# A change to a kernel

A Trainium2 kernel in Tile for eight cores. Each change is traced through the code before it is run; then its result is given, and at the end why.

## The inputs

From the reference program:

~~~python
D_MODEL = 1024
BATCH = 1
SEQ = 1024
DEPTH = 1
CHUNK = 64
N_MEM = 256
HGRN_HEADS = 4
HGRN_DK = 128
HGRN_DV = 128
HGRN_QK = HGRN_HEADS * HGRN_DK
HGRN_WIDTH = HGRN_HEADS * HGRN_DV
SB_HEADS = 8
SB_HEAD_DIM = 64
SB_WIDTH = SB_HEADS * SB_HEAD_DIM
SB_BLOCK = 128
XATTN_HEADS = 4
XATTN_HEAD_DIM = D_MODEL // XATTN_HEADS
D_FF = ((8 * D_MODEL // 3 + 255) // 256) * 256
EPS = 1e-6
IN_SIZES = (HGRN_QK, HGRN_QK, HGRN_WIDTH, HGRN_WIDTH, SB_WIDTH, SB_WIDTH, SB_WIDTH)
IN_OFFSETS = tuple(int(v) for v in np.cumsum(IN_SIZES)[:-1])
D_IN = int(sum(IN_SIZES))
kernel_name = 'hybrid_hgrn2_stickbreaking_xattn_block'
_drawn_inputs = setup_float32
def setup_float32(seed: int = 0) -> dict:
    key = jax.random.key(0)
    ks = jax.random.split(key, 20)
    def w(k, shape, fan_in):
        return jax.random.normal(k, shape, jnp.float32) * fan_in ** -0.5
    def gain(k, shape):
        return 1.0 + 0.02 * jax.random.normal(k, shape, jnp.float32)
    return dict(
        x=jax.random.normal(ks[0], (BATCH, SEQ, D_MODEL), jnp.float32),
        mem=jax.random.normal(ks[1], (BATCH, N_MEM, D_MODEL), jnp.float32),
        g_mix=gain(ks[2], (DEPTH, D_MODEL)),
        w_in=w(ks[3], (DEPTH, D_MODEL, D_IN), D_MODEL),
        lb_table=0.5 * jax.random.normal(ks[4], (DEPTH + 1, HGRN_QK), jnp.float32),
        g_hgrn=gain(ks[5], (DEPTH, HGRN_WIDTH)),
        w_gate=w(ks[6], (DEPTH, D_MODEL, 2 * D_MODEL), D_MODEL),
        w_proj_a=w(ks[7], (DEPTH, HGRN_WIDTH, D_MODEL), HGRN_WIDTH),
        w_proj_b=w(ks[8], (DEPTH, SB_WIDTH, D_MODEL), SB_WIDTH),
        w_out=w(ks[9], (DEPTH, D_MODEL, D_MODEL), D_MODEL),
        g_xattn=gain(ks[10], (DEPTH, D_MODEL)),
        g_mem=gain(ks[11], (DEPTH, D_MODEL)),
        w_xq=w(ks[12], (DEPTH, D_MODEL, D_MODEL), D_MODEL),
        w_xkv=w(ks[13], (DEPTH, D_MODEL, 2 * D_MODEL), D_MODEL),
        w_xo=w(ks[14], (DEPTH, D_MODEL, D_MODEL), D_MODEL),
        g_ffn=gain(ks[15], (DEPTH, D_MODEL)),
        w_ffn_in=w(ks[16], (DEPTH, D_MODEL, 2 * D_FF), D_MODEL),
        w_ffn_out=w(ks[17], (DEPTH, D_FF, D_MODEL), D_FF),
        g_final=gain(ks[18], (D_MODEL,)),
    )
def setup_float32(seed=0):
    import zlib
    import numpy as np
    out = dict(_drawn_inputs(seed))
    spreads = {}
    factors = {'g_mix': 4.231,
     'lb_table': 2.915,
     'g_hgrn': 8.0,
     'g_xattn': 8.0,
     'g_mem': 8.0,
     'g_ffn': 14.431,
     'g_final': 8.453}
    for name, (base, spread) in spreads.items():
        noise = np.random.default_rng([zlib.crc32(name.encode()), seed]).standard_normal(out[name].shape)
        drawn = base * np.exp(spread * noise) if base else spread * noise
        out[name] = __import__('jax').numpy.asarray(drawn.astype(out[name].dtype))
    for name, factor in factors.items():
        out[name] = (out[name] * factor).astype(out[name].dtype)
    return out
def setup_inputs():
    return {k: jnp.asarray(v).astype(jnp.bfloat16) for k, v in setup_float32(0).items()}
~~~

## The kernel

This version passes the check below. Parts that the changes do not touch are left out, as marked.

~~~python
import numpy as np
import ml_dtypes
from concourse import mybir
import concourse.bass as bass
from concourse.libnrt import PhysicalAddress, get_dma_mask_from_physical, logical_to_physical_core_id
BF = mybir.dt.bfloat16
HF = mybir.dt.float16
F32 = mybir.dt.float32
U16 = mybir.dt.uint16
AF = mybir.ActivationFunctionType
ALU = mybir.AluOpType
AX = mybir.AxisListType
RG = [list(range(8))]
EPS = 1e-6
CORES = ("core_a", "core_b", "hbm")
def input_shard_spec():
    return {"w_gate": (None, None, CORES)}
def _consts():
    i = np.arange(128)
    eye = (i[:, None] == i[None, :]).astype(np.float32)
    later = -(i[:, None] >= i[None, :]).astype(np.float32)
    neg = -np.ones((128, 128), np.float32)
    pos = np.ones((128, 128), np.float32)
    strict = (i[:, None] < i[None, :]).astype(np.float32)
    fill = np.where(strict > 0, 0.0, -60000.0)
    cb = np.concatenate([eye, later, neg, pos, strict, fill], axis=1).astype(np.float16)
    ib = eye.astype(ml_dtypes.bfloat16)
    masks = []
    for m in (64, 32, 16, 8, 4, 2, 1):
        s, t = i[:, None], i[None, :]
        masks.append((s // (2 * m) == t // (2 * m)) & (s % (2 * m) < m) & (t % (2 * m) >= m))
    masks.append(i[:, None] == i[None, :])
    cm = np.concatenate(masks, axis=1).astype(np.uint16)
    return cb, cm, ib
def kernel(tc, ins, outs):
    nc = tc.nc
    sync_dep = mybir.DependencyInfo(mybir.DependencyClass.Sync, mybir.DependencyReason.DATA)
    order_dep = mybir.DependencyInfo(mybir.DependencyClass.NoSync, mybir.DependencyReason.DATA)
    V, S, G, T = nc.vector, nc.scalar, nc.gpsimd, nc.tensor
    pid = nc.partition_id()
    half = pid // 4
    head = pid % 4
    cb_np, cm_np, ib_np = _consts()
    cb_d = nc.inline_tensor(cb_np, name="cb_table")
    cm_d = nc.inline_tensor(cm_np, name="cm_table")
    ib_d = nc.inline_tensor(ib_np, name="ib_table")
    window = []
    def load(out, in_, eng=None, depth=4):
        d = (eng or nc.sync).dma_start(out=out, in_=in_)
        if len(window) >= depth:
            tc.add_manual_dep(d.ins, window[-depth].ins.name, sync_dep, reason="prefetch window")
        window.append(d)
        return d
    def after(a, b):
        tc.add_manual_dep(a.ins, b.ins.name, order_dep, reason="order")
        return a
    with (
        tc.sbuf_pool(name="wts", bufs=1) as wp,
        tc.sbuf_pool(name="keep", bufs=1) as kp,
        tc.psum_pool(name="ps", bufs=3) as pp,
        tc.psum_pool(name="pz", bufs=5) as pq,
    ):
        rot = tc.sbuf_pool(name="rot", bufs=2)
        rp = rot.__enter__()
        def bank():
            return pp.tile([128, 512], F32, name="bank", tag="bank")
        def zbank():
            return pq.tile([128, 512], F32, name="zbank", tag="z")
        tables = []
        def table(*prev):
            t = S.preload_act_table_set("natural_log_exp_and_others")
            for p in prev:
                after(t, p)
            tables.append(t)
        def after_table(a):
            return after(a, tables[-1])
        table()
        def at(name, shape, dt, off):
            return wp.tile(shape, dt, name=name, offset=off)
        def c4(ap):
            return ap.rearrange("p (c t) -> p c t", t=128)
        x_sb = []
        xin = ins["x"][0]
        wi = ins["w_in"][0].rearrange("(k p) n -> p k n", p=128)
        def load_x(j):
            t = at("x%d" % j, [128, 1024], BF, 2048 * j)
            load(t[:], xin[j * 128:(j + 1) * 128, :], depth=8)
            x_sb.append(t)
        def load_rows(w, nm, step):
            v = ins[nm][0].rearrange("(k p) n -> p k n", p=128)
            for k in range(0, v.shape[1], step):
                load(w[:, k:k + step, :], v[:, k:k + step, :])
        cb = kp.tile([128, 768], HF, name="cb")
        ident, later, neg, _, strict, fill = (cb[:, i * 128:(i + 1) * 128] for i in range(6))
        idb = kp.tile([128, 128], BF, name="idb")
        gr = kp.tile([34, 128], BF, name="gr")
        nc.scalar.dma_start(out=idb[:], in_=ib_d[:])
        load_x(0)
        for i, nm in enumerate(("g_mix", "g_xattn", "g_mem", "g_ffn")):
            nc.scalar.dma_start(out=gr[8 * i:8 * i + 8, :], in_=ins[nm][0].rearrange("(k p) -> k p", p=128))
        nc.scalar.dma_start(out=gr[32:34, :], in_=ins["lb_table"][:, bass.ds(nc.scalar.partition_id() % 4 * 128, 128)])
        for j in range(1, 4):
            load_x(j)
        ws = at("ws", [128, 8, 192], BF, 32768)
        for i in range(3):
            load(ws[:, :, i * 64:(i + 1) * 64], wi[:, :, bass.ds(pid * 64 + (2048 + 512 * i), 64)], depth=8)
        for j in range(4, 8):
            load_x(j)
        nc.sync.dma_start(out=cb[:], in_=cb_d[:])
        wh = [at("wh%d" % i, [128, 8, 128], BF, 38912 + 2048 * i) for i in range(4)]
        mem_sb = at("mem_sb", [128, 2, 1024], BF, 63488)
        w_kv = at("w_kv", [128, 8, 2, 128], BF, 67584)
        for i, c0 in enumerate((512, 0, 1536, 1024)):
            load(wh[i][:], wi[:, :, bass.ds(head * 128 + c0, 128)])
        wg = at("wg", [128, 8, 256], BF, 55296)
        load(wg[:], ins["w_gate"][0].rearrange("(k p) n -> p k n", p=128))
        ghb = kp.tile([128, 128], BF, name="ghb")
        load(ghb[:], ins["g_hgrn"][0:1, bass.ds(head * 128, 128)].to_broadcast([128, 128]))
        cm = kp.tile([128, 1024], U16, name="cm")
        load(cm[:], cm_d[:])
        load(mem_sb[:], ins["mem"][0].rearrange("(a p) d -> p a d", p=128))
        wkv_v = ins["w_xkv"][0].rearrange("(k p) (b n) -> p k b n", p=128, b=2)
        for b in range(2):
            load(w_kv[:, :, b, :], wkv_v[:, :, b, bass.ds(pid * 128, 128)])
        x_own = kp.tile([128, 1024], BF, name="x_own", tag="t2")
        load(x_own[:], xin[bass.ds(pid * 128, 128), :])
        w_pa = at("w_pa", [128, 4, 1024], BF, 122880)
        w_pb = at("w_pb", [128, 4, 1024], BF, 131072)
        load_rows(w_pa, "w_proj_a", 1)
        load_rows(w_pb, "w_proj_b", 1)
        eps = kp.tile([128, 1], F32, name="eps")
        V.memset(eps[:], EPS)
        ones32 = kp.tile([128, 128], F32, name="ones32")
        V.memset(ones32[:], 1.0)
        pos_t = kp.tile([128, 128], HF, name="pos_t")
        V.memset(pos_t[:], 1.0)
        pos = pos_t[:]
        zo = kp.tile([128, 2], F32, name="zo")
        V.memset(zo[:, 0:1], 0.0)
        V.memset(zo[:, 1:2], 1.0)
        jm = kp.tile([128, 1], F32, name="jm")
        V.tensor_copy(jm[:], zo[:, bass.ds(half, 1)])
        ss = kp.tile([128, 10], F32, name="ss")
        rs = kp.tile([128, 10], F32, name="rs")
        V.memset(ss[:], 0.0)
        gain = kp.tile([128, 34], F32, name="gain")
        g_mix, g_xat, g_mem, g_ffn = (gain[:, 8 * i:8 * i + 8] for i in range(4))
        lbm = kp.tile([128, 1], F32, name="lbm")
        lbe = kp.tile([128, 2], F32, name="lbe")
        lbs = kp.tile([128, 1], F32, name="lbs")
        lb2 = kp.tile([128, 2], F32, name="lb2")
        nom = kp.tile([128, 1], F32, name="nom")
        gx16 = kp.tile([128, 8], F32, name="gx16")
        rs_own = kp.tile([128, 4], F32, name="rs_own")
        lb0, lb1 = lb2[:, 0:1], lb2[:, 1:2]
        def exchange(dst, src, pattern, repeat=False, stream=None):
            with tc.collective(replica_groups=RG, shared_outs=[dst], sems=1, stream=stream) as cc:
                (recv,) = cc.sems
                kw = {"repeat": pattern} if repeat else {"rearrange": pattern}
                inc = cc.remote_dma_broadcast_einops(dst, src, remote_sem=recv, **kw)
                cc.wait_inc(recv, inc, acquire=[dst])
        A2A = "R p S f -> S p R f"
        ALL = "R p f -> S p R f"
        hT = at("hT", [128, 8, 1024], BF, 16384)
        ws2 = at("ws2", [128, 8, 192], HF, 35840)
        wh2 = [at("wh2_%d" % i, [128, 8, 128], HF, 47104 + 2048 * i) for i in range(4)]
        wg2 = at("wg2", [128, 8, 256], HF, 59392)
# ... lines 168 to 170 left out
        vv = at("vv", [128, 8, 64], HF, 76288)
        def scaled(dst, src, eng, g=None):
            g = g_mix if g is None else g
            eng.tensor_tensor(dst, src, g.unsqueeze(2).to_broadcast(list(dst.shape)), op=ALU.mult)
        def turn(j):
            for g2 in range(2):
                tp = (pp if g2 else pq).tile([128, 4, 128], BF, name="tp", tag="bank" if g2 else "z")
                for k in range(4):
                    T.transpose(tp[:, k, :], x_sb[j][:, (g2 * 4 + k) * 128:(g2 * 4 + k + 1) * 128], idb[:])
                dst = hT[:, g2 * 4:g2 * 4 + 4, j * 128:(j + 1) * 128]
                if g2 == 0:
                    V.tensor_copy(dst, tp[:])
                else:
                    S.activation(dst, tp[:], AF.Copy)
        gram = [None, None]
        def squares(j):
            if j >= 4:
                sq = rp.tile([128, 1024], BF, name="sq", tag="hx")
                S.activation(sq[:], x_sb[j][:], AF.Square, accum_out=ss[:, j:j + 1])
                return
            if j % 4 == 0:
                gram[j // 4] = pp.tile([128, 4, 128], F32, name="gram", tag="bank")
            g_ = gram[j // 4][:, j % 4, :]
            t = slice(j * 128, j * 128 + 128)
            for k in range(8):
                T.matmul(g_, hT[:, k, t], hT[:, k, t], start=(k == 0), stop=(k == 7))
            gd = rp.tile([128, 128], F32, name="gd", tag="sqc")
            V.scalar_tensor_tensor(gd[:], g_, 1.0, idb[:], op0=ALU.mult, op1=ALU.mult, accum_out=ss[:, j:j + 1])
        dgs = {}
        def rs_a(h4):
            c = slice(h4 * 4, h4 * 4 + 4)
            after_table(S.activation(rs[:, c], ss[:, c], AF.Ln, scale=1.0 / 1024, bias=eps[:]))
            r_ = S.activation(rs[:, c], rs[:, c], AF.Exp, scale=-0.5)
            dgs[h4] = rp.tile([128, 4, 128], HF, name="dg", tag="ma")
            V.tensor_tensor(dgs[h4][:], idb[:].unsqueeze(1).to_broadcast([128, 4, 128]),
                            rs[:, c].unsqueeze(2).to_broadcast([128, 4, 128]), op=ALU.mult)
            return r_
        def rs_b(h4):
            rb = bank()
            T.matmul(rb[:], pos, dgs[h4][:].rearrange("p a t -> p (a t)"), start=True, stop=True)
            S.activation(rsb[:, h4 * 512:h4 * 512 + 512], rb[:], AF.Copy)
        def sb_qk(hf):
            c = slice(hf * 512, hf * 512 + 512)
            qk = zbank()
            for k in range(8):
                T.matmul(qk[:], ws2[:, k, 0:128], hT[:, k, c], start=(k == 0), stop=(k == 7))
            return qk
        def qk_out(hf, qk):
            c = slice(hf * 512, hf * 512 + 512)
            V.scalar_tensor_tensor(qT[:, c], qk[0:64, :], 0.125, rsb[0:64, c], op0=ALU.mult, op1=ALU.mult)
            V.tensor_tensor(kT[:, c], qk[64:128, :], rsb[64:128, c], op=ALU.mult)
        def sb_v(hf):
            vb = zbank()
            for j in range(4):
                for k in range(8):
                    T.matmul(vb[:, j * 64:(j + 1) * 64], hT[:, k, (hf * 4 + j) * 128:(hf * 4 + j + 1) * 128],
                             ws2[:, k, 128:192], start=(k == 0), stop=(k == 7))
            return vb
        def v_out(hf, vb):
            V.tensor_tensor(vv[:, hf * 4:hf * 4 + 4, :], vb[:, 0:256].rearrange("p (j d) -> p j d", d=64),
                            rs[:, hf * 4:hf * 4 + 4].unsqueeze(2).to_broadcast([128, 4, 64]), op=ALU.mult)
        snd_g = kp.tile([128, 8, 2, 128], HF, name="snd_g", tag="x2")
        gbs = {}
        def gates(hf, i):
            gb = gbs[hf, i] = bank()
            for k in range(8):
                T.matmul(gb[:], wg2[:, k, i * 128:(i + 1) * 128], hT[:, k, hf * 512:hf * 512 + 512],
                         start=(k == 0), stop=(k == 7))
        def gates_out(hf, i):
            S.activation(snd_g[:, hf * 4:hf * 4 + 4, i, :], c4(gbs[hf, i][:]), AF.Copy)
        EN = mybir.EngineType
        hand = tc.manual_schedule(engines={EN.PE, EN.Activation, EN.DVE})
        hand.__enter__()
        turn(0)
        turn(1)
        turn(2)
        squares(0)
        turn(3)
        squares(1)
        gp = pq.tile([128, 34], BF, name="gp", tag="z")
        T.transpose(gp[:], gr[:], idb[0:34, 0:34])
        V.tensor_copy(gain[:], gp[:])
        scaled(ws2[:, 0:4, :], ws[:, 0:4, :], G, g_mix[:, 0:4])
        squares(2)
        scaled(ws2[:, 4:8, :], ws[:, 4:8, :], V, g_mix[:, 4:8])
        squares(3)
        rs_a(0)
        qk0 = sb_qk(0)
        squares(4)
        rs_b(0)
        turn(4)
        squares(5)
        vb0 = sb_v(0)
        turn(5)
        qk_out(0, qk0)
        squares(6)
        turn(6)
        squares(7)
        v_out(0, vb0)
        turn(7)
        last_rs = rs_a(1)
        scaled(wh2[0][:], wh[0][:], G)
        qk1 = sb_qk(1)
        rs_b(1)
        vb1 = sb_v(1)
        qk_out(1, qk1)
        V.tensor_tensor(lbm[:], gain[:, 32:33], gain[:, 33:34], op=ALU.max)
        V.tensor_scalar(lbe[:], gain[:, 32:34], lbm[:], None, op0=ALU.subtract)
        lbx = after_table(S.activation(lbe[:], lbe[:], AF.Exp, accum_out=lbs[:]))
        scaled(wh2[1][:], wh[1][:], V)
        v_out(1, vb1)
        V.tensor_copy(rs_own[:], rs[:, bass.ds(half * 4, 4)])
        V.reciprocal(lbs[:], lbs[:])
        V.tensor_scalar_mul(lb2[:], lbe[:], lbs[:])
        V.tensor_scalar_mul(nom[:], lb2[:, 1:2], -1.0)
        scaled(wh2[2][:], wh[2][:], G)
        scaled(wg2[:, 0:4, :], wg[:, 0:4, :], G, g_mix[:, 0:4])
        V.tensor_scalar_mul(gx16[:], g_xat, 1.0 / 16)
        fp, qp, gq = bank(), bank(), bank()
        def h_cols(dst, i):
            for k in range(8):
                T.matmul(dst[:], wh2[i][:, k, :], hT[:, k, bass.ds(half * 512, 512)], start=(k == 0), stop=(k == 7))
        def h_rows(dst, i):
            for c in range(4):
                for k in range(8):
                    T.matmul(dst[:, c * 128:(c + 1) * 128], hT[:, k, bass.ds(half * 512 + c * 128, 128)], wh2[i][:, k, :],
                             start=(k == 0), stop=(k == 7))
        fs = at("fs", [128, 512], F32, 100864)
# ... lines 299 to 307 left out
        gs = at("gs", [128, 4, 128], HF, 114176)
        rsb_own = rsb[:, bass.ds(half * 512, 512)]
        own4 = rs_own[:].unsqueeze(2).to_broadcast([128, 4, 128])
        pieces = []
# ... lines 312 to 314 left out
        for kb in range(7, -1, -1):
            for hf in (1, 0):
                q0, q1 = max(512 * hf, 128 * kb), 512 * hf + 512
                if q0 < q1:
                    order.append((kb, hf, q0, q1))
        ofs = [77312, 86528]
        def soft(fn, *deps):
            for d_ in (last_rs, lbx):
                after(fn, d_)
            softs.append(fn)
        def piece(n):
            kb, hf, q0, q1 = order[n]
            W = q1 - q0
# ... lines 328 to 340 left out
        def running(n):
            kb, hf, q0, q1, W, diag, lbf, old = pieces[n]
            if old is None or kb == 0:
                return
            t = sums[n]
            o0 = old[1] - q0
            V.tensor_tensor(t[:, o0:W], lbf[:, o0:W], old[0][:], op=ALU.add)
            if o0:
                V.tensor_copy(t[:, 0:o0], lbf[:, 0:o0])
        sums = {}
        def piece_(n):
            piece(n)
            sums[n] = tot[order[n][1]][0] if order[n][0] > 0 else None
# ... lines 354 to 378 left out
        A = at("A", [128, 4, 128], HF, 12288)
# ... lines 380 to 389 left out
        def t_f32(name):
            return wp.tile([128, 512], F32, name=name, tag="dl", bufs=5, offset=36864)
        def t_hf(name):
            return wp.tile([128, 512], HF, name=name, tag="el", bufs=5, offset=2048)
        dvs, evs, zts, sps = {}, {}, {}, {}
        MS = (64, 32, 16, 8, 4, 2, 1, 0)
        def pairs(ap, m):
            return c4(ap).rearrange("p c (n two m) -> p c n two m", two=2, m=m)
        def diffs(li, E):
            m = MS[li]
            dvs[li] = t_f32("dv")
            b5 = b[:].rearrange("p (n two m) -> p n two m", two=2, m=m)
            d5 = dvs[li][:].rearrange("p (n two m) -> p n two m", two=2, m=m)
            ref = b5[:, :, 0, m - 1:m].to_broadcast([128, 256 // m, m])
            E.tensor_tensor(d5[:, :, 0, :], ref, b5[:, :, 0, :], op=ALU.subtract)
            E.tensor_tensor(d5[:, :, 1, :], b5[:, :, 1, :], ref, op=ALU.subtract)
        def decays(li):
            evs[li] = t_hf("ev")
            after_table(S.activation(evs[li][:], dvs[li][:], AF.Exp))
        def operands(li):
            m = MS[li]
            zts[li] = wp.tile([128, 512], HF, name="zt", tag="zt", bufs=2, offset=13312)
            for i0, o in ((0, kh), (1, qh)):
                V.tensor_tensor(pairs(zts[li][:], m)[:, :, :, i0, :], pairs(evs[li][:], m)[:, :, :, i0, :],
                                o[:].rearrange("p c (n two m) -> p c n two m", two=2, m=m)[:, :, :, i0, :], op=ALU.mult)
        def level(li):
            sps[li] = bank()
            for c in range(4):
                cc_ = slice(c * 128, (c + 1) * 128)
                l_, r_ = (zts[li][:, cc_], zts[li][:, cc_]) if MS[li] else (kh[:, c, :], qh[:, c, :])
                T.matmul(sps[li][:, cc_], l_, r_, start=True, stop=True)
        def keep_level(li):
            mk = cm[:, li * 128:(li + 1) * 128].unsqueeze(1).to_broadcast([128, 4, 128])
            V.copy_predicated(A[:], mk, c4(sps[li][:]))
# ... lines 424 to 427 left out
        def logits(n):
            kb, hf, q0, q1, W, diag, lbf, old = pieces[n]
            pz = pzs[n] = zbank()
            T.matmul(pz[:, 0:W], kT[:, kb * 128:(kb + 1) * 128], qT[:, q0:q1], start=True, stop=False)
            if old is not None:
                T.matmul(pz[:, old[1] - q0:W], neg, old[0][:], start=False, stop=False, skip_group_check=True)
            if diag:
                T.matmul(pz[:, 0:128], ident, fill, start=False, stop=False, skip_group_check=True)
            T.matmul(pz[:, 0:W], later, lbf[:], start=False, stop=True)
        def weights(n):
            W = pieces[n][4]
            aws[n] = wp.tile([128, 512], HF, name="aw", tag="aw", bufs=2, offset=119136)
            exps.append(after_table(S.activation(aws[n][:, 0:W], pzs[n][:, 0:W], AF.Exp)))
        def values(n):
            kb, hf, q0, q1, W, diag, lbf, old = pieces[n]
            T.matmul(oacc[hf][0:64, q0 - 512 * hf:q1 - 512 * hf], vv[:, kb, :], aws[n][:, 0:W],
                     start=first[hf], stop=(kb == 0), skip_group_check=True)
            first[hf] = False
# ... lines 446 to 480 left out
        tk2 = pp.tile([128, 4, 128], HF, name="tk2", tag="bank")
# ... lines 482 to 540 left out
        keep_level(5)
        V.tensor_scalar_mul(stb[0][:], rcv_st[:, bass.ds(head, 1), :].rearrange("p a t -> p (a t)"), jm[:])
        for c in range(1, 4):
            V.scalar_tensor_tensor(stb[c][:], stb[0][:], pre[:, c - 1:c], st[c - 1][:], op0=ALU.mult, op1=ALU.add)
# ... lines 545 to 548 left out
        keep_level(7)
        ob = bank()
        for c in range(4):
            T.matmul(ob[:, c * 128:(c + 1) * 128], qb[:, c, :], stb[c][:], start=(c == 0), stop=False,
                     skip_group_check=True)
        for c in range(4):
            T.matmul(ob[:, c * 128:(c + 1) * 128], A[:, c, :], vh[:, c, :], start=False, stop=(c == 3),
                     skip_group_check=True)
        gates_out(1, 0)
        oss = kp.tile([128, 4], F32, name="oss")
        ors = kp.tile([128, 4], F32, name="ors")
        for c in range(4):
            osq = rp.tile([128, 128], BF, name="osq", tag="osq")
            S.activation(osq[:], ob[:, c * 128:(c + 1) * 128], AF.Square, accum_out=oss[:, c:c + 1])
        after_table(S.activation(ors[:], oss[:], AF.Ln, scale=1.0 / 128, bias=eps[:]))
        last_ors = S.activation(ors[:], ors[:], AF.Exp, scale=-0.5)
        logits(8)
        values(7)
# ... lines 567 to 574 left out
        ty = pp.tile([128, 4, 128], HF, name="ty", tag="bank")
        for c in range(4):
            T.transpose(ty[:, c, :], ya[:, c, :], ident)
        gates(1, 1)
        snd_ya = at("snd_ya", [128, 8, 128], HF, 107008)
        V.tensor_copy(snd_ya[:].rearrange("p (j c) t -> p j (c t)", j=2),
                      ty[:].rearrange("p c t -> p (c t)").unsqueeze(1).to_broadcast([128, 2, 512]))
        rcv_ya = at("rcv_ya", [128, 8, 128], HF, 102912)
        exchange(rcv_ya[:], snd_ya[:], A2A, stream="ya")
        logits(10)
        values(9)
        gates_out(1, 1)
        weights(10)
        gate = kp.tile([128, 16, 128], HF, name="gate")
        exchange(gate[:].rearrange("p (r i) t -> p r (i t)", i=2), snd_g[:].rearrange("p s i t -> p s (i t)"),
                 A2A, stream="gate")
        rs_row = kp.tile([128, 128], HF, name="rs_row")
        V.tensor_copy(rs_row[:], rsb[:, bass.ds(pid * 128, 128)])
        mT = at("mT", [128, 8, 256], BF, 51200)
        w_kv2 = at("w_kv2", [128, 8, 256], HF, 55296)
        scaled(w_kv2[:], w_kv[:].rearrange("p k b n -> p k (b n)"), G, g_mem)
        mgr = bank()
        for a in range(2):
            for g2 in range(2):
                tm = (pp if g2 else pq).tile([128, 4, 128], BF, name="tm", tag="bank" if g2 else "z")
                for k in range(4):
                    T.transpose(tm[:, k, :], mem_sb[:, a, (g2 * 4 + k) * 128:(g2 * 4 + k + 1) * 128], idb[:])
                V.tensor_copy(mT[:, g2 * 4:g2 * 4 + 4, a * 128:(a + 1) * 128], tm[:])
        logits(11)
        values(10)
        for a in range(2):
            t = slice(a * 128, a * 128 + 128)
            for k in range(8):
                T.matmul(mgr[:, t], mT[:, k, t], mT[:, k, t], start=(k == 0), stop=(k == 7))
        for a in range(2):
            gd = rp.tile([128, 128], F32, name="gd", tag="sqc")
            V.scalar_tensor_tensor(gd[:], mgr[:, a * 128:a * 128 + 128], 1.0, idb[:], op0=ALU.mult, op1=ALU.mult,
                                   accum_out=ss[:, 8 + a:9 + a])
        weights(11)
        exps.append(after_table(S.activation(rs[:, 8:10], ss[:, 8:10], AF.Ln, scale=1.0 / 1024, bias=eps[:])))
        exps.append(after_table(S.activation(rs[:, 8:10], rs[:, 8:10], AF.Exp, scale=-0.5)))
        sig_table = S.preload_act_table_set("sigmoid_and_others")
        for e in exps:
            after(sig_table, e)
        values(11)
        snd_yb = at("snd_yb", [64, 8, 128], HF, 93696)
        V.tensor_copy(snd_yb[:, 4:8, :], c4(oacc[1][0:64, :]))
        S.activation(snd_yb[:, 0:4, :], c4(oacc[0][0:64, :]), AF.Copy)
        rcv_yb = kp.tile([64, 8, 128], HF, name="rcv_yb", tag="t4")
        exchange(rcv_yb[:], snd_yb[:], A2A, stream="yb")
        w_o = at("w_o", [128, 8, 1024], BF, 139264)
        w_q = at("w_q", [128, 8, 1024], BF, 32768)
        w_xo = at("w_xo", [128, 8, 1024], BF, 16384)
        load_rows(w_o, "w_out", 1)
        load_rows(w_q, "w_xq", 1)
        w_qv = w_q[:].bitcast(HF)
        for k in range(8):
            G.tensor_scalar_mul(w_qv[:, k, :], w_q[:, k, :], gx16[:, k:k + 1])
        load_rows(w_xo, "w_xo", 1)
        fv = ins["w_ffn_in"][0].rearrange("(k p) (b n) -> p k b n", p=128, b=2)
        fo = ins["w_ffn_out"][0].rearrange("(k p) n -> p k n", p=128)
        ffn = []
        def load_ffn(u, o_in, o_out):
            n = min(4, 22 - 4 * u)
            wi_ = at("f_in%d" % u, [128, 8, 2, n * 128], BF, o_in)
            wo_ = at("f_out%d" % u, [128, n, 1024], BF, o_out)
            for b_ in range(2):
                for k in range(0, 8, 2):
                    load(wi_[:, k:k + 2, b_, :], fv[:, k:k + 2, b_, u * 512:u * 512 + n * 128])
            for i in range(n):
                load(wo_[:, i, :], fo[:, 4 * u + i, :])
            ffn.append((n, wi_, wo_))
        kv = at("kv", [128, 8, 512], HF, 8192)
        dgm = rp.tile([128, 2, 128], HF, name="dgm", tag="ma")
        V.tensor_tensor(dgm[:], idb[:].unsqueeze(1).to_broadcast([128, 2, 128]),
                        rs[:, 8:10].unsqueeze(2).to_broadcast([128, 2, 128]), op=ALU.mult)
        rbm = zbank()
        T.matmul(rbm[:, 0:256], pos, dgm[:].rearrange("p a t -> p (a t)"), start=True, stop=True)
        rsm = rp.tile([128, 256], F32, name="rsm", tag="sqc")
        S.activation(rsm[:], rbm[:, 0:256], AF.Copy)
        kvp = bank()
        for k in range(8):
            T.matmul(kvp[:, 0:256], w_kv2[:, k, 0:128], mT[:, k, :], start=(k == 0), stop=(k == 7))
        for a in range(2):
            for k in range(8):
                T.matmul(kvp[:, 256 + a * 128:384 + a * 128], mT[:, k, a * 128:(a + 1) * 128], w_kv2[:, k, 128:256],
                         start=(k == 0), stop=(k == 7))
        snd_kv = kp.tile([128, 512], HF, name="snd_kv")
        V.tensor_tensor(snd_kv[:, 0:256], kvp[:, 0:256], rsm[:], op=ALU.mult)
        V.tensor_tensor(c4(snd_kv[:, 256:512]), c4(kvp[:, 256:512]), rs[:, 8:10].unsqueeze(2).to_broadcast([128, 2, 128]),
                        op=ALU.mult)
        exchange(kv[:], snd_kv[:], ALL, repeat=True, stream="kv")
        tx = pp.tile([128, 8, 128], BF, name="tx", tag="bank")
        for k in range(8):
            T.transpose(tx[:, k, :], x_own[:, k * 128:(k + 1) * 128], idb[:])
        xT = kp.tile([128, 8, 128], BF, name="xT")
        S.activation(xT[:], tx[:], AF.Copy)
        def gate_in(a):
            gv = gate[:, a * 8:a * 8 + 8, :]
            V.tensor_tensor(gv, gv, rs_row[:].unsqueeze(1).to_broadcast([128, 8, 128]), op=ALU.mult)
        def gate_on(a):
            gv = gate[:, a * 8:a * 8 + 8, :]
            sg = S.activation(gv, gv, AF.Sigmoid)
            after(sg, sig_table)
            return sg
        yaT = kp.tile([128, 4, 128], HF, name="yaT")
        V.tensor_copy(yaT[:], rcv_ya[:, bass.ds(half * 4, 4), :])
        gate_in(0)
        sg0 = gate_on(0)
# ... lines 684 to 686 left out
        ybT = kp.tile([128, 4, 128], HF, name="ybT")
# ... lines 688 to 690 left out
        def proj(w, kn, rhs, between=None):
            bk = [bank(), zbank()]
            kh_ = kn // 2
            for h2_ in range(2):
                for n in range(8):
                    for k in range(h2_ * kh_, h2_ * kh_ + kh_):
                        T.matmul(bk[n // 4][:, (n % 4) * 128:(n % 4 + 1) * 128], w[:, k, n * 128:(n + 1) * 128],
                                 rhs[:, k, :], start=(k == 0 and n % 4 == 0), stop=(k == kn - 1),
                                 skip_group_check=True)
                    if h2_ == 1 and n % 4 == 3:
                        yield n // 4, slice(n // 4 * 4, n // 4 * 4 + 4), c4(bk[n // 4][:])
                if h2_ == 0 and between:
                    between()
        mT2 = rp.tile([128, 8, 128], HF, name="mT2", tag="mT2", bufs=1)
        mb = rp.tile([128, 8, 128], HF, name="mb", tag="mb", bufs=1)
        for g2, sl, p in proj(w_pa, 4, yaT):
            V.tensor_tensor(mb[:, sl, :], p, gate[:, sl, :], op=ALU.mult)
        for g2, sl, p in proj(w_pb, 4, ybT):
            ma = rp.tile([128, 4, 128], HF, name="ma", tag="ma")
            V.tensor_tensor(ma[:], p, gate[:, 8 + g2 * 4:12 + g2 * 4, :], op=ALU.mult)
            V.tensor_tensor(mT2[:, sl, :], ma[:], mb[:, sl, :], op=ALU.add)
        load_ffn(0, 72192, 88576)
        load_ffn(1, 96768, 113152)
        class Norm:
            def __init__(self, column=False):
                self.ssp = zbank()
                self.n = 1 if column else 128
                self.rs = rp.tile([128, self.n], F32, name="rsc", tag="rsc%d" % self.n)
                self.sq = []
            def square(self, xs):
                sq = rp.tile([128, 4, 128], BF, name="sqc", tag="sqc")
                S.activation(sq[:], xs, AF.Square)
                self.sq.append(sq)
            def total(self):
                for i in range(8):
                    sq = self.sq[i // 4][:, i % 4, :]
                    l_, r_ = (sq, pos[:, 0:1]) if self.n == 1 else (pos, sq)
                    T.matmul(self.ssp[:, 0:self.n], l_, r_, start=(i == 0), stop=(i == 7))
                after_table(S.activation(self.rs[:], self.ssp[:, 0:self.n], AF.Ln, scale=1.0 / 1024, bias=eps[:]))
                after_table(S.activation(self.rs[:], self.rs[:], AF.Exp, scale=-0.5))
            def all(self, n):
                return self.rs[:].unsqueeze(1).to_broadcast([128, n, 128])
        def residual(src, old, oldg, g, x_, xg_, nrm):
            for g2, sl, p in src:
                for i in range(4):
                    n = g2 * 4 + i
                    V.scalar_tensor_tensor(xg_[:, n, :], p[:, i, :], g[:, n:n + 1], oldg[:, n, :], op0=ALU.mult, op1=ALU.add)
                V.tensor_tensor(x_[:, sl, :], p, old[:, sl, :], op=ALU.add)
                nrm.square(x_[:, sl, :])
        x1 = at("x1", [128, 8, 128], F32, 0)
        x1h = kp.tile([128, 8, 128], HF, name="x1h", tag="t2")
        n2 = Norm(True)
        x1p = []
        for g2, sl, p in proj(w_o, 8, mT2):
            V.tensor_tensor(x1h[:, sl, :], p, xT[:, sl, :], op=ALU.add)
            n2.square(x1h[:, sl, :])
            x1p.append((sl, p))
        for sl, p in x1p:
            V.tensor_tensor(x1[:, sl, :], p, xT[:, sl, :], op=ALU.add)
        x1f = kp.tile([128, 8, 128], F32, name="x1f", tag="xg")
        G.tensor_tensor(x1f[:], x1[:], g_ffn.unsqueeze(2).to_broadcast([128, 8, 128]), op=ALU.mult)
        qx = at("qx", [128, 8, 128], HF, 4096)
        pr = rp.tile([128, 4, 256], HF, name="pr", tag="mT2", bufs=1)
        mx = kp.tile([128, 4], F32, name="mx")
        sm = kp.tile([128, 4], F32, name="sm")
        pT = kp.tile([128, 4, 2, 128], HF, name="pT", tag="t4")
        oT = at("oT", [128, 8, 128], HF, 6144)
        qbk = [zbank(), zbank()]
        scs, obk, tpps = [bank(), bank()], {}, {}
        def part(bk, w, rhs, g2, kh_):
            for n in range(4):
                for k in range(kh_ * 4, kh_ * 4 + 4):
                    T.matmul(bk[g2][:, n * 128:(n + 1) * 128], w[:, k, (g2 * 4 + n) * 128:(g2 * 4 + n + 1) * 128],
                             rhs[:, k, :], start=(k == 0 and n == 0), stop=(k == 7), skip_group_check=True)
        def q_out(g2):
            m_ = slice(g2 * 4, g2 * 4 + 2)
            V.tensor_copy(qx[:, m_, :], c4(qbk[g2][:])[:, 0:2, :])
            m_ = slice(g2 * 4 + 2, g2 * 4 + 4)
            S.copy(qx[:, m_, :], c4(qbk[g2][:])[:, 2:4, :])
        def score(hd):
            sc = scs[hd // 2][:, hd % 2 * 256:hd % 2 * 256 + 256]
            for kk in range(2):
                T.matmul(sc, qx[:, 2 * hd + kk, :], kv[:, 2 * hd + kk, 0:256], start=(kk == 0), stop=(kk == 1))
        def soften(hd):
            sc = scs[hd // 2][:, hd % 2 * 256:hd % 2 * 256 + 256]
            h1 = slice(hd, hd + 1)
            V.tensor_reduce(mx[:, h1], sc, axis=AX.X, op=ALU.max, negate=True)
            V.tensor_scalar_mul(mx[:, h1], mx[:, h1], n2.rs[:])
            after_table(S.activation(pr[:, hd, :], sc, AF.Exp, bias=mx[:, h1], scale=n2.rs[:], accum_out=sm[:, h1]))
        def divide(hd):
            h1 = slice(hd, hd + 1)
            V.reciprocal(sm[:, h1], sm[:, h1])
            V.tensor_scalar_mul(pr[:, hd, :], pr[:, hd, :], sm[:, h1])
        def turn_back(g2):
            tpp = pq.tile([128, 4, 128], HF, name="tpp", tag="z")
            for i in range(2):
                for nb in range(2):
                    T.transpose(tpp[:, i * 2 + nb, :], pr[:, g2 * 2 + i, nb * 128:(nb + 1) * 128], ident)
            S.activation(pT[:, g2 * 2:g2 * 2 + 2, :, :].rearrange("p a b t -> p (a b) t"), tpp[:], AF.Copy)
        def heads_out(g2):
            op4 = bank()
            for i in range(4):
                mm = g2 * 4 + i
                for nb in range(2):
                    T.matmul(op4[:, i * 128:(i + 1) * 128], kv[:, mm, 256 + nb * 128:384 + nb * 128], pT[:, mm // 2, nb, :],
                             start=(nb == 0), stop=(nb == 1))
            m_ = slice(g2 * 4, g2 * 4 + 2)
            V.tensor_copy(oT[:, m_, :], c4(op4[:])[:, 0:2, :])
            m_ = slice(g2 * 4 + 2, g2 * 4 + 4)
            S.copy(oT[:, m_, :], c4(op4[:])[:, 2:4, :])
        part(qbk, w_qv, x1h, 0, 0)
        part(qbk, w_qv, x1h, 0, 1)
        n2.total()
        q_out(0)
        part(qbk, w_qv, x1h, 1, 0)
        score(0)
        score(1)
        part(qbk, w_qv, x1h, 1, 1)
        soften(0)
        q_out(1)
        soften(1)
        divide(0)
        divide(1)
        turn_back(0)
        score(2)
        score(3)
        soften(2)
        soften(3)
        heads_out(0)
        divide(2)
        divide(3)
        load_ffn(2, 139264, 122880)
        xbk = [zbank(), zbank()]
        part(xbk, w_xo, oT, 0, 0)
        turn_back(1)
        part(xbk, w_xo, oT, 1, 0)
        heads_out(1)
        def xo_out():
            for g2 in range(2):
                part(xbk, w_xo, oT, g2, 1)
                yield g2, slice(g2 * 4, g2 * 4 + 4), c4(xbk[g2][:])
        load_ffn(3, 32768, 131072)
        x2 = kp.tile([128, 8, 128], F32, name="x2", tag="x2")
        x2g = kp.tile([128, 8, 128], BF, name="x2g")
        x2b = kp.tile([128, 8, 128], HF, name="x2b", tag="t4")
# ... lines 836 to 839 left out
        gfb = kp.tile([128, 1024], BF, name="gfb")
        load(gfb[:], ins["g_final"][:].unsqueeze(0).to_broadcast([128, 1024]))
        hand.__exit__(None, None, None)
        n3.total()
        h3 = kp.tile([128, 8, 128], HF, name="h3", tag="t2")
        for g2 in range(2):
            sl = slice(g2 * 4, g2 * 4 + 4)
            G.tensor_copy(x2b[:, sl, :], x2[:, sl, :])
            hx = rp.tile([128, 4, 128], F32, name="hx", tag="hx")
# ... lines 849 to 851 left out
        for k in range(8):
            T.matmul(yacc[k // 4][:, k % 4 * 128:(k % 4 + 1) * 128], x2b[:, k, :], ident, start=(k % 4 == 0), stop=False,
                     skip_group_check=True)
        for u, (n, wi_, wo_) in enumerate(ffn):
            rhs = x2g if u == 0 else h3
            w_ = n * 128
            gb, ub = bank(), zbank()
            for kk, bsel in ((0, 0), (0, 1), (1, 0), (1, 1)) if u == 0 else ((0, 0), (1, 0), (0, 1), (1, 1)):
                for dst in ((gb, ub)[bsel],):
# ... lines 861 to 864 left out
            sl_ = rp.tile([128, 512], HF, name="silu", tag="silu")
            hid = rp.tile([128, 512], BF, name="hid", tag="hid", bufs=3)
            if u == 0:
                gsc = rp.tile([128, 512], F32, name="gsc", tag="hx")
                usc = rp.tile([128, 512], F32, name="usc", tag="hx")
# ... lines 870 to 882 left out
        every = [wp.tile([128, 7, 512], BF, name="every%d" % c, offset=72192 + 7168 * c) for c in range(2)]
        for e in every:
            G.memset(e[:], 0.0)
        fss = kp.tile([128, 2], F32, name="fss")
        frs = kp.tile([128, 1], F32, name="frs")
        for c in range(2):
            fsq = rp.tile([128, 512], BF, name="fsq", tag="sqc")
# ... lines 890 to 895 left out
        for c in range(2):
            yo = kp.tile([128, 512], BF, name="yo%d" % c, tag="yo%d" % c)
# ... lines 898 to 920 left out
~~~

## The check

Each version is built for the chip and then run in the instruction-level simulator with its race detector on. The run must end, and the outputs must be finite and agree with the reference within bounds. A version can fail by a data race, a semaphore race, a deadlock, NaN or inf, wrong values, a read of memory that it has not written, or a refusal by the build. The simulator fills memory that was never written with NaN and refuses most reads of bytes that still belong to an earlier tile. Tile gives a tile its slot at its first write; tiles of one tag take their slots in the order in which the code first writes them, while other ready work may be reordered; a deadlock over slots is found when the kernel is built.

## Change 1, to the kernel above

~~~diff
--- before.py
+++ after.py
@@ -1,5 +1,4 @@
 import numpy as np
-import ml_dtypes
 from concourse import mybir
 import concourse.bass as bass
 from concourse.libnrt import PhysicalAddress, get_dma_mask_from_physical, logical_to_physical_core_id
@@ -24,26 +23,21 @@
     strict = (i[:, None] < i[None, :]).astype(np.float32)
     fill = np.where(strict > 0, 0.0, -60000.0)
     cb = np.concatenate([eye, later, neg, pos, strict, fill], axis=1).astype(np.float16)
-    ib = eye.astype(ml_dtypes.bfloat16)
     masks = []
     for m in (64, 32, 16, 8, 4, 2, 1):
         s, t = i[:, None], i[None, :]
         masks.append((s // (2 * m) == t // (2 * m)) & (s % (2 * m) < m) & (t % (2 * m) >= m))
     masks.append(i[:, None] == i[None, :])
     cm = np.concatenate(masks, axis=1).astype(np.uint16)
-    return cb, cm, ib
+    return cb, cm
 def kernel(tc, ins, outs):
     nc = tc.nc
     sync_dep = mybir.DependencyInfo(mybir.DependencyClass.Sync, mybir.DependencyReason.DATA)
     order_dep = mybir.DependencyInfo(mybir.DependencyClass.NoSync, mybir.DependencyReason.DATA)
     V, S, G, T = nc.vector, nc.scalar, nc.gpsimd, nc.tensor
-    pid = nc.partition_id()
-    half = pid // 4
-    head = pid % 4
-    cb_np, cm_np, ib_np = _consts()
+    cb_np, cm_np = _consts()
     cb_d = nc.inline_tensor(cb_np, name="cb_table")
     cm_d = nc.inline_tensor(cm_np, name="cm_table")
-    ib_d = nc.inline_tensor(ib_np, name="ib_table")
     window = []
     def load(out, in_, eng=None, depth=4):
         d = (eng or nc.sync).dma_start(out=out, in_=in_)
@@ -93,14 +87,19 @@
         cb = kp.tile([128, 768], HF, name="cb")
         ident, later, neg, _, strict, fill = (cb[:, i * 128:(i + 1) * 128] for i in range(6))
         idb = kp.tile([128, 128], BF, name="idb")
-        gr = kp.tile([34, 128], BF, name="gr")
-        nc.scalar.dma_start(out=idb[:], in_=ib_d[:])
-        load_x(0)
+        gr = kp.tile([32, 128], BF, name="gr")
+        lr = kp.tile([2, 128], BF, name="lr")
+        oneb = kp.tile([128, 128], BF, name="oneb")
+        V.memset(oneb[:], 1.0)
+        G.affine_select(idb[:], oneb[:], [[-1, 128]], ALU.is_equal, 0.0, base=0, channel_multiplier=1)
+        for j in range(4):
+            load_x(j)
         for i, nm in enumerate(("g_mix", "g_xattn", "g_mem", "g_ffn")):
             nc.scalar.dma_start(out=gr[8 * i:8 * i + 8, :], in_=ins[nm][0].rearrange("(k p) -> k p", p=128))
-        nc.scalar.dma_start(out=gr[32:34, :], in_=ins["lb_table"][:, bass.ds(nc.scalar.partition_id() % 4 * 128, 128)])
-        for j in range(1, 4):
-            load_x(j)
+        nc.scalar.dma_start(out=lr[:], in_=ins["lb_table"][:, bass.ds(nc.scalar.partition_id() % 4 * 128, 128)])
+        pid = nc.partition_id()
+        half = pid // 4
+        head = pid % 4
         ws = at("ws", [128, 8, 192], BF, 32768)
         for i in range(3):
             load(ws[:, :, i * 64:(i + 1) * 64], wi[:, :, bass.ds(pid * 64 + (2048 + 512 * i), 64)], depth=8)
@@ -178,7 +177,7 @@
                 for k in range(4):
                     T.transpose(tp[:, k, :], x_sb[j][:, (g2 * 4 + k) * 128:(g2 * 4 + k + 1) * 128], idb[:])
                 dst = hT[:, g2 * 4:g2 * 4 + 4, j * 128:(j + 1) * 128]
-                if g2 == 0:
+                if g2 == 0 or j in (5, 7):
                     V.tensor_copy(dst, tp[:])
                 else:
                     S.activation(dst, tp[:], AF.Copy)
@@ -248,31 +247,34 @@
         turn(3)
         squares(1)
         gp = pq.tile([128, 34], BF, name="gp", tag="z")
-        T.transpose(gp[:], gr[:], idb[0:34, 0:34])
-        V.tensor_copy(gain[:], gp[:])
+        T.transpose(gp[:, 0:32], gr[:], idb[0:32, 0:32])
+        V.tensor_copy(gain[:, 0:32], gp[:, 0:32])
         scaled(ws2[:, 0:4, :], ws[:, 0:4, :], G, g_mix[:, 0:4])
+        scaled(ws2[:, 4:8, :], ws[:, 4:8, :], V, g_mix[:, 4:8])
         squares(2)
-        scaled(ws2[:, 4:8, :], ws[:, 4:8, :], V, g_mix[:, 4:8])
         squares(3)
+        squares(4)
         rs_a(0)
+        turn(4)
         qk0 = sb_qk(0)
-        squares(4)
+        turn(5)
+        squares(5)
         rs_b(0)
-        turn(4)
-        squares(5)
+        turn(6)
+        squares(6)
         vb0 = sb_v(0)
-        turn(5)
+        turn(7)
         qk_out(0, qk0)
-        squares(6)
-        turn(6)
         squares(7)
         v_out(0, vb0)
-        turn(7)
         last_rs = rs_a(1)
         scaled(wh2[0][:], wh[0][:], G)
         qk1 = sb_qk(1)
+        gp2 = pq.tile([128, 2], BF, name="gp2", tag="z")
+        T.transpose(gp2[:], lr[:], idb[0:2, 0:2])
         rs_b(1)
         vb1 = sb_v(1)
+        V.tensor_copy(gain[:, 32:34], gp2[:])
         qk_out(1, qk1)
         V.tensor_tensor(lbm[:], gain[:, 32:33], gain[:, 33:34], op=ALU.max)
         V.tensor_scalar(lbe[:], gain[:, 32:34], lbm[:], None, op0=ALU.subtract)
@@ -581,6 +583,13 @@
                       ty[:].rearrange("p c t -> p (c t)").unsqueeze(1).to_broadcast([128, 2, 512]))
         rcv_ya = at("rcv_ya", [128, 8, 128], HF, 102912)
         exchange(rcv_ya[:], snd_ya[:], A2A, stream="ya")
+        w_o = at("w_o", [128, 8, 1024], BF, 139264)
+        w_q = at("w_q", [128, 8, 1024], BF, 32768)
+        load_rows(w_o, "w_out", 1)
+        load_rows(w_q, "w_xq", 1)
+        w_qv = w_q[:].bitcast(HF)
+        for k in range(8):
+            V.tensor_scalar_mul(w_qv[:, k, :], w_q[:, k, :], gx16[:, k:k + 1])
         logits(10)
         values(9)
         gates_out(1, 1)
@@ -622,14 +631,7 @@
         S.activation(snd_yb[:, 0:4, :], c4(oacc[0][0:64, :]), AF.Copy)
         rcv_yb = kp.tile([64, 8, 128], HF, name="rcv_yb", tag="t4")
         exchange(rcv_yb[:], snd_yb[:], A2A, stream="yb")
-        w_o = at("w_o", [128, 8, 1024], BF, 139264)
-        w_q = at("w_q", [128, 8, 1024], BF, 32768)
         w_xo = at("w_xo", [128, 8, 1024], BF, 16384)
-        load_rows(w_o, "w_out", 1)
-        load_rows(w_q, "w_xq", 1)
-        w_qv = w_q[:].bitcast(HF)
-        for k in range(8):
-            G.tensor_scalar_mul(w_qv[:, k, :], w_q[:, k, :], gx16[:, k:k + 1])
         load_rows(w_xo, "w_xo", 1)
         fv = ins["w_ffn_in"][0].rearrange("(k p) (b n) -> p k b n", p=128, b=2)
         fo = ins["w_ffn_out"][0].rearrange("(k p) n -> p k n", p=128)
@@ -664,11 +666,6 @@
         V.tensor_tensor(c4(snd_kv[:, 256:512]), c4(kvp[:, 256:512]), rs[:, 8:10].unsqueeze(2).to_broadcast([128, 2, 128]),
                         op=ALU.mult)
         exchange(kv[:], snd_kv[:], ALL, repeat=True, stream="kv")
-        tx = pp.tile([128, 8, 128], BF, name="tx", tag="bank")
-        for k in range(8):
-            T.transpose(tx[:, k, :], x_own[:, k * 128:(k + 1) * 128], idb[:])
-        xT = kp.tile([128, 8, 128], BF, name="xT")
-        S.activation(xT[:], tx[:], AF.Copy)
         def gate_in(a):
             gv = gate[:, a * 8:a * 8 + 8, :]
             V.tensor_tensor(gv, gv, rs_row[:].unsqueeze(1).to_broadcast([128, 8, 128]), op=ALU.mult)
@@ -709,6 +706,11 @@
             ma = rp.tile([128, 4, 128], HF, name="ma", tag="ma")
             V.tensor_tensor(ma[:], p, gate[:, 8 + g2 * 4:12 + g2 * 4, :], op=ALU.mult)
             V.tensor_tensor(mT2[:, sl, :], ma[:], mb[:, sl, :], op=ALU.add)
+        tx = pp.tile([128, 8, 128], BF, name="tx", tag="bank")
+        for k in range(8):
+            T.transpose(tx[:, k, :], x_own[:, k * 128:(k + 1) * 128], idb[:])
+        xT = kp.tile([128, 8, 128], BF, name="xT")
+        S.activation(xT[:], tx[:], AF.Copy)
         load_ffn(0, 72192, 88576)
         load_ffn(1, 96768, 113152)
         class Norm:
@@ -771,12 +773,6 @@
             sc = scs[hd // 2][:, hd % 2 * 256:hd % 2 * 256 + 256]
             for kk in range(2):
                 T.matmul(sc, qx[:, 2 * hd + kk, :], kv[:, 2 * hd + kk, 0:256], start=(kk == 0), stop=(kk == 1))
-        def soften(hd):
-            sc = scs[hd // 2][:, hd % 2 * 256:hd % 2 * 256 + 256]
-            h1 = slice(hd, hd + 1)
-            V.tensor_reduce(mx[:, h1], sc, axis=AX.X, op=ALU.max, negate=True)
-            V.tensor_scalar_mul(mx[:, h1], mx[:, h1], n2.rs[:])
-            after_table(S.activation(pr[:, hd, :], sc, AF.Exp, bias=mx[:, h1], scale=n2.rs[:], accum_out=sm[:, h1]))
         def divide(hd):
             h1 = slice(hd, hd + 1)
             V.reciprocal(sm[:, h1], sm[:, h1])
@@ -806,16 +802,29 @@
         score(0)
         score(1)
         part(qbk, w_qv, x1h, 1, 1)
-        soften(0)
+        def peak(hd):
+            h1 = slice(hd, hd + 1)
+            V.tensor_reduce(mx[:, h1], scs[hd // 2][:, hd % 2 * 256:hd % 2 * 256 + 256], axis=AX.X, op=ALU.max,
+                            negate=True)
+            V.tensor_scalar_mul(mx[:, h1], mx[:, h1], n2.rs[:])
+        def spread(hd):
+            h1 = slice(hd, hd + 1)
+            after_table(S.activation(pr[:, hd, :], scs[hd // 2][:, hd % 2 * 256:hd % 2 * 256 + 256], AF.Exp, bias=mx[:, h1],
+                                     scale=n2.rs[:], accum_out=sm[:, h1]))
+        peak(0)
+        peak(1)
+        spread(0)
         q_out(1)
-        soften(1)
+        spread(1)
+        score(2)
+        score(3)
         divide(0)
         divide(1)
+        peak(2)
         turn_back(0)
-        score(2)
-        score(3)
-        soften(2)
-        soften(3)
+        peak(3)
+        spread(2)
+        spread(3)
         heads_out(0)
         divide(2)
         divide(3)
~~~

### Trace

1. The diff, in order:
 - `_consts`: the bf16 table and its inline tensor go.
 - `pid`, `half`, `head` move below the small loads.
 - `idb` comes from a new `oneb` and `G.affine_select`; `gr` shrinks to 32 rows; new `lr` [2,128].
 - `turn`: j = 5 and 7 evacuate both halves on V.
 - Opening schedule: `squares`, `turn`, `rs_a` reordered; the z tile `gp` is split, adding `gp2`.
 - `w_o` (139264) and `w_q` (32768) are loaded after the "ya" exchange; the scaling moves from G to V.
 - `tx`/`xT` move after the two projections.
 - `soften` becomes `peak` and `spread`; `score(2)`, `score(3)` move ahead of `divide(0)`.

2. Who writes `idb`? `V.memset(oneb[:], 1.0)` fills 128 x 128; the select computes p - i and keeps 1.0 where that equals 0, filling 0.0 elsewhere. Row 0 keeps column 0, row 64 column 64, row 127 column 127. This is an identity. Both operands are SBUF tiles, legal for GpSimd, and the first transpose depends on `idb` through Tile. `ib_np` has no printed reader left.

3. Are the moved scalars defined before use? The first use of `pid` is the `ws` load, directly below the new definition; `half` first appears at `jm`, `head` at the `wh` loads. The `lr` load calls `nc.scalar.partition_id()` itself. Names close.

4. Does `gain` still get all 34 columns? `T.transpose(gp[:, 0:32], gr[:], idb[0:32, 0:32])` yields [128,32]; the four gain loads write rows 0-7, 8-15, 16-23, 24-31. `lr` is [2,128], its transpose [128,2], and `V.tensor_copy(gain[:, 32:34], gp2[:])` precedes `lbm` on V. The Trainium skill says that 2-byte transposes write PSUM in pairs; counts of 32 and 2 are even with unit step, so every element lands at its own address. Columns 32 and 33 of `gp` are neither written nor read.

5. Could the opening order starve a PSUM tag? `turn` takes one z tile (first half) and one bank tile. z first writes from `turn(4)`: tp4, qk0, tp5, tp6, vb0, tp7, qk1, gp2, vb1, over five slots. tp7, the sixth, takes tp4's slot, freed by a V copy that needs only the transposes. qk1 can take tp5's slot, gp2 tp6's, vb1 qk0's or tp7's; `qk_out(0)` frees qk0 and stands before the later V work. It needs `rsb` from `rs_b(0)`, and PE issues that before `turn(6)`. On V, the gain copy waits for the `gp2` transpose, placed on PE ahead of `rs_b(1)` and vb1, so neither engine waits on something behind it. On the bank tag, `gram` is released after `squares(3)`; indices 4 and up use ACT on `x_sb`, with no PSUM. No cycle.

6. Does `rs_a(0)` read finished sums? `ss[:, 0:4]` comes from `squares(0..3)`, all issued earlier; `squares(4)` only adds column 4. `rs_a(1)` follows `squares(7)`, and `x_sb[4..7]` keep their addresses at 8192-16383. Complete.

7. Does the early `w_q` land on live data? It covers 32768-49151. Printed earlier occupants are `ws` (32768-35839), `ws2` (35840-38911), `wh` (38912-47103), the "dl" tiles (36864-47103) and `wh2[0]` (47104-49151). The printed uses of those precede the move. `mT` at 51200 and `w_kv2` at 55296 are outside. `w_o` covers 139264-155647, starting where `w_pb` ends. The Tile release waits on older occupants remain in force.

8. Could those waits now close a cycle? V is in hand order, and the new `V.tensor_scalar_mul(w_qv[:, k, :], ...)` wait for the `w_q` loads. A cycle needs an occupant of either region whose last reader depends on V work behind these eight multiplies. Later V readers include `rs_row` reading `rsb`, the `tm` copies and the `mgr` reductions; PE still reads `qT`, `kT` and the running sums. `vv` is at 76288, the piece regions start at 77312 and 86528, `mem_sb` is at 63488, `aw` at 119136: all outside. The offsets of `rsb`, `qT`, `kT` are in lines left out (partly left out: 168-170). `rsb` cannot cover 35840 upward while `ws2` is live in `rs_b`. No printed line shows an overlap, so no cycle is established.

9. Load window: `load_rows` waits on the fourth previous load. The sequence w_pa, w_pb, w_o, w_q, w_xo is unchanged, as no load stood between the old and new places, so the window gains no backward edge. `gx16` is written on V long before. For k = 0, 3 and 7 the multiply covers 1024 columns exactly in place, same 2-byte size, so output and input coincide rather than partially overlap. `part(qbk, w_qv, ...)` comes later.

10. `tx`/`xT`: `x_own` and `x1h` share tag "t2". The transposes read `x_own` before `x1h` is first written, so its release is possible. `xT` is written by ACT ahead of `proj(w_o, ...)`. Bank order becomes pa, pb, tx, wo, scs0, scs1: wo takes pa's slot, scs0 pb's, scs1 tx's, and op4 wo's after the `x1` adds. Three slots suffice.

11. Does `score(2)` read finished `qx`? It reads blocks 4 and 5, `score(3)` 6 and 7; `q_out(1)` writes 4-5 on V and 6-7 on ACT before both. `peak(2)` follows the scores. For head 0, `peak` writes `mx[:, 0:1]`, `spread` reads it and writes `pr` and `sm`, then `divide(0)`; `n2.rs` comes from `n2.total()`. `peak(1)` and `spread(0)` share a bank on two engines, where the Trainium skill warns of collisions; Tile orders same-bank accesses within a tensor. `turn_back(0)` follows both divides, and V needs nothing of it before `peak(3)`.

12. Space: `oneb` and `lr` add 256 bytes each. From the printed tiles: fixed region 155648, kp about 33824, rot about 19008, so 208480; with 512 more, 208992. About 4000 bytes remain below about 208 KiB. Hidden kp tiles could use part, but no printed line exceeds it.

13. Weighing: the riskiest new access is the V scaling of `w_q`, which could stall the hand order. The printed offsets put every visible later-read tile outside its region, and the load order is unchanged; the unseen offsets of `rsb`, `qT` and `kT` are the residue. Arithmetic, tag rotation and dependencies close elsewhere. The forecast is a pass, with a slot deadlock as the main alternative.

Verdict before the run: it passes the check (chance of passing: 73 in 100).

### Result

The version passed the check.

## Why change 1 passed

A near version read memory that it had not written, or went out of bounds:

~~~text
concourse.bass_interp.WorkerFailure: Worker process crashed during simulation: 2 (exit code 1), 6 (exit code 1), 8 (exit code 1)
Worker 2 raised RuntimeError: Attempt to read data for sbuf tensor qx_1360 (id: 194) accessed memory that's potentially conflicting with
- ev_870 (line 395, id: 142)
(The other workers' errors are in this exception's `raised`, and on stderr.)
~~~

From that version to this one:

~~~diff
--- before.py
+++ after.py
@@ -803,6 +803,4 @@
         score(1)
         part(qbk, w_qv, x1h, 1, 1)
-        score(2)
-        score(3)
         def peak(hd):
             h1 = slice(hd, hd + 1)
@@ -819,4 +817,6 @@
         q_out(1)
         spread(1)
+        score(2)
+        score(3)
         divide(0)
         divide(1)
~~~

The easiest place to break was the moved scores. In the passing version `score(2)` and `score(3)` follow `q_out(1)`, which writes `qx` blocks 4 and 5 with `V.tensor_copy` and blocks 6 and 7 with `S.copy`. `score(hd)` reads `qx[:, 2 * hd + kk, :]`, so heads 2 and 3 read exactly those four blocks.

The rule comes from the code and the check: Tile makes a read depend on writes traced before it, and the simulator refuses most reads of bytes that still belong to an earlier tile.

The near version differs only in placing the two calls after `part(qbk, w_qv, x1h, 1, 1)`, ahead of `q_out(1)`. Only blocks 0 to 3 were written then. `qx` starts at 4096, so blocks 4 to 7 occupy 5120 to 6143. Five "el" slots of 1024 bytes start at 2048, and the fourth is 5120 to 6143. The message names the pair, `qx_1360` against `ev_870`; the exact read is likely head 2 or 3.

The early `w_q` load is the other risk: it covers 32768 to 49151, and the run found no cycle over it.

On a chip. No chip run of this version is shown, and a pass in the simulator leaves that open.

The trace in hindsight. The forecast was right. Step 11 decided it: "`q_out(1)` writes 4-5 on V and 6-7 on ACT before both" is the order that the near version lacked. Recounted, step 12 holds: 155648 + 33824 + 19008 = 208480 with small tiles padded to 32 bytes, plus 512 gives 208992, leaving about 4000 of about 208 KiB. Step 13 ranked the `w_q` scaling as the riskiest access, while the near version failed on the access that step 11 closed. Steps 7 and 8 rested partly on left-out lines, among them the offset of `rsb` and calls to `diffs` and `h_cols`; the pass settles the stall doubt for the build and simulator only.

To carry over. When matmuls that read part of a tile are moved earlier in a hand-ordered schedule, list the blocks each one reads and check that the calls writing those blocks still come first in the code. Where the tile sits at a fixed offset over older tiles, work out which old tile's bytes a too-early read would meet.
